# A change to a kernel

A Trainium2 kernel in raw Bass. Each change is traced through the code before it is run; then its result is given, and at the end why.

## The inputs

From the reference program:

~~~python
D_MODEL = 2048
BATCH = 1
SEQ = 256
DEPTH = 1
CHUNK = 64
Q_BLOCK = 128
HEAD_DIM = 128
D_MIX = D_MODEL
D_SB = D_MIX // 2
D_CH = D_MIX - D_SB
N_HEADS_SB = D_SB // HEAD_DIM
N_HEADS_CH = D_CH // HEAD_DIM
LEFT_CHUNKS = 8
BAND = LEFT_CHUNKS + 1
REL_CLIP = 256
N_REL = REL_CLIP + CHUNK
D_IN = 4 * D_SB + 4 * D_CH
NORM_EPS = 1e-6
NEG_BIG = -1e30
MLA_NOPE = 128
MLA_ROPE = 64
MLA_V = 128
MLA_HEADS = D_MODEL // MLA_V
MLA_Q_RANK = 768
MLA_KV_RANK = 512
MLA_QK = MLA_NOPE + MLA_ROPE
ROPE_THETA = 10000.0
SWA_HEAD_DIM = 64
SWA_HEADS = D_MODEL // SWA_HEAD_DIM
SWA_KV_HEADS = 4
SWA_GROUP = SWA_HEADS // SWA_KV_HEADS
WINDOW = 128
BLOCK = 128
REL_BUCKETS = 32
REL_MAX_DIST = 128
D_FF = 5632
CONV_WIDTH = 3
EPS = 1e-6
NEG = -1e30
MLA_IN = MLA_Q_RANK + MLA_KV_RANK + MLA_ROPE
SWA_Q = SWA_HEADS * SWA_HEAD_DIM
SWA_KV = SWA_KV_HEADS * SWA_HEAD_DIM
N_BRANCH = 2
IN_COLS = MLA_IN + SWA_Q + 2 * SWA_KV + N_BRANCH * D_MODEL
_drawn_inputs = setup_inputs
def setup_inputs(seed=0):
    out = dict(first_inputs(seed))
    for name, value in second_inputs(seed + 1).items():
        if name != "x":
            out[name + "_2"] = value
    return out
def setup_inputs(seed=0):
    import zlib
    import numpy as np
    out = dict(_drawn_inputs(seed))
    spreads = {}
    factors = {'norm_g': 6.122,
     'q_norm_g': 8.0,
     'k_norm_g': 8.0,
     'rel_bias': 8.0,
     'g_q_lat_2': 50.392,
     'g_kv_lat_2': 23.096,
     'sinks_2': 56.128,
     'conv_b_2': 200.0,
     'c_2': 3.509,
     'w_ada_2': 3.298,
     'b_ada_2': 8.0,
     'g_pre_mix_2': 8.0,
     'g_post_mix_2': 8.0,
     'w_in_2': 4.818,
     'w_uq_2': 5.144,
     'w_ukv_2': 4.839,
     'rel_bias_2': 44.38,
     'w_o_2': 4.82,
     'g_pre_ffn_2': 8.0,
     'g_post_ffn_2': 8.0,
     'w_up_2': 4.689,
     'conv_w_2': 4.679,
     'w_down_2': 4.686}
    for name, (base, spread) in spreads.items():
        noise = np.random.default_rng([zlib.crc32(name.encode()), seed]).standard_normal(out[name].shape)
        drawn = base * np.exp(spread * noise) if base else spread * noise
        out[name] = __import__('jax').numpy.asarray(drawn.astype(out[name].dtype))
    for name, factor in factors.items():
        out[name] = (out[name] * factor).astype(out[name].dtype)
    return out
~~~

## The kernel

This version passes the check below. Parts that the changes do not touch are left out, as marked.

~~~python
from contextlib import ExitStack, contextmanager
import numpy as np
import concourse.bass as bass
from concourse import mybir
F32 = mybir.dt.float32
F32R = mybir.dt.float32r
BF16 = mybir.dt.bfloat16
ALU = mybir.AluOpType
ACT = mybir.ActivationFunctionType
AX = mybir.AxisListType
ds = bass.ds
P = 128
SEQ = 256
ST = SEQ // P
D = 2048
KT = D // P
PANEL = 512
SLOTS = KT // 2
# ... lines 19 to 22 left out
HD = 128
# ... lines 24 to 27 left out
MLA_H, ROPE, Q_RANK, KV_RANK = 16, 64, 768, 512
QT, VT = Q_RANK // P, KV_RANK // P
# ... lines 30 to 37 left out
C_ADA, C_CONVB, C_CONVW = 128, 256, 384
PARAM_ROWS = [108, 96, FT * 2, FT * 2, FT * 2, FT * 2]
SH1, SC1, GT1, SH2, SC2, GT2 = range(6)
class Tally:
# ... lines 42 to 47 left out
        if self.i is not None and key in self.stride:
# ... lines 49 to 52 left out
    def ready(self, sem, k=1):
        return self._next(("ready", sem.name), k) + self.credits.get(sem.name, 0)
    def free(self, sem, k=1):
        return self._next(("free", sem.name), k)
    def skip(self, sem, k=1, what="ready"):
        self._next((what, sem.name), k)
# ... lines 59 to 64 left out
        before = dict(self.count)
# ... lines 66 to 74 left out
def block_kernel(nc, x, norm_g, w_in, q_norm_g, k_norm_g, rel_bias, w_out, c_2, w_ada_2, b_ada_2,
# ... lines 76 to 79 left out
    with ctx:
# ... lines 81 to 89 left out
        def sem(name):
            s = ctx.enter_context(nc.semaphore(name))
            semaphores[name] = s
            return s
# ... lines 94 to 97 left out
        aT_hi, aT_lo = aT[:, :, 0, :], aT[:, :, 1, :]
# ... lines 99 to 102 left out
        def rows(at, width):
            return arena[:, at:at + ST * width].rearrange("p (s n) -> p s n", s=ST)
        X = rows(0, D)
# ... lines 106 to 130 left out
        qkT = sb("qkT", [P, 2 * SEQ])
        s_sb = sb("s_sb", [P, 2, 384])
        pT = sb("pT", [P, 2, 384])
        bias = sb("bias", [P, 1024])
        cosT, sinT = [bias[:, 384 + SEQ * j:384 + SEQ * (j + 1)].rearrange("p (s n) -> p s n", s=ST) for j in range(2)]
        stage_r, tmp_r = stage[:, :, 0, :], stage[:, :, 1, :]
        krT = [qkT[:, SEQ * e:SEQ * (e + 1)] for e in range(2)]
        qrT = s_sb[:, 1, 0:SEQ]
        kv_inv = pT[:, 0, 0:SEQ]
# ... lines 140 to 145 left out
        ones = sb("ones", [P, P])
        col = sb("col", [P, 6 * P])
        mod = sb("mod", [P, 6, KT])
        silu_c = sb("silu_c", [P, KT])
        gains = sb("gains", [P, 4, KT])
# ... lines 151 to 162 left out
        PS = ctx.enter_context(nc.psum_tensor("PS", [P, 8, 512], F32))
        B_T, B_S0, B_S1, B_P, B_O = 2, 3, 4, 5, 7
        B_G = 6
        B_UP1 = 4
        B_Z = ((4, 3), (6, 5))
        table = qkT[0:BUCKETS + 1, 0:SWA_H]
        hot = pT[0:BUCKETS + 1, 0, 0:383]
        expanded = pT[0:SWA_H, 1, 0:383]
        conv_g = [s_sb[:, 0, 0:SEQ], pT[:, 0, 0:SEQ]]
        conv_u = [s_sb[:, 1, 0:SEQ], pT[:, 1, 0:SEQ]]
# ... lines 173 to 178 stand in the diff
        hi_ready, lo_ready = sem("hi_ready"), sem("lo_ready")
        chunk_used = sem("chunk_used")
        acc_ready = sem("acc_ready")
        acc_free = [sem("acc_free0"), sem("acc_free1")]
        gate_ready = sem("gate_ready")
        gates_used = sem("gates_used")
        ada_landed = [sem("ada_landed0"), sem("ada_landed1")]
# ... lines 186 to 198 left out
        act_step, dve_step, pool_step = sem("act_step"), sem("dve_step"), sem("pool_step")
        var_ready, std_ready = sem("var_ready"), sem("std_ready")
        x2_ready = sem("x2_ready")
        rows_ready = sem("rows_ready")
        rows_T = sem("rows_T")
        aT_hi_ready, aT_ready = sem("aT_hi_ready"), sem("aT_ready")
# ... lines 205 to 218 left out
        k_acc, k_out, v_acc, v_out = sem("k_acc"), sem("k_out"), sem("v_acc"), sem("v_out")
        kv_diag, kv_spread, kv_inv_ready = sem("kv_diag"), sem("kv_spread"), sem("kv_inv_ready")
        acc_zeroed, row_landed, ffn_row_landed = sem("acc_zeroed"), sem("row_landed"), sem("ffn_row_landed")
        spread_done, g_read, g_copied = sem("spread_done"), sem("g_read"), sem("g_copied")
        conv_b, conv_sum = sem("conv_b"), sem("conv_sum")
        conv_a, conv_d, conv_s, y_done = sem("conv_a"), sem("conv_d"), sem("conv_s"), sem("y_done")
        y_hi, y_ready = sem("y_hi"), sem("y_ready")
# ... lines 226 to 231 stand in the diff
        def part_of(buf, m, width):
            if width == PANEL:
                return buf[:, m % RING, :]
            if width == UQ:
                return buf[:, m % RING, 0:UQ]
            return buf[:, m % RING, :].rearrange("p (k n) -> p k n", k=2)[:, :, 0:width]
        def lat_width(m):
# ... lines 239 to 248 left out
        COLUMNS = ((0, 1), (2, 3), (4,), (5,), (6,), (7,), (), ())
# ... lines 250 to 255 left out
        N_PANELS = 16 + 4 + 3 + 1 + 4 + 4 + 4 + 4
        UQ, N_UQ, N_UKV = 4 * (HD + ROPE), 4 * QT, 4 * VT
        @block.sync
        def _(sp):
# ... lines 260 to 273 left out
            def load_chunk(w, j, c0, first=False, width=PANEL):
                load(w[2 * P * j:2 * P * (j + 1), ds(c0, width)].rearrange("(k p) n -> p k n", p=P), first)
# ... lines 276 to 280 left out
            def panel(w, c0, following, beside=None, width=PANEL):
                for slot in range(SLOTS):
                    if slot + RING < SLOTS:
                        load_chunk(w, slot + RING, c0, width=width)
# ... lines 285 to 300 left out
            for j, (a, b) in enumerate(X_PIECES):
                sp.dma_start(X[:, :, a:b], x[0, :, a:b].rearrange("(s p) n -> p s n", p=P)).then_inc(x_landed[j], 16)
# ... lines 303 to 309 left out
            def chunk_bias(h):
# ... lines 311 to 313 left out
                for q0 in (0, CHUNK):
                    first, end = 2 * P * b + CHUNK - q0, 2 * P * (b + 1)
                    src = bass.AP(rel_bias.tensor, h * N_REL, [[1, CHUNK], [1, end - first]])
                    sp.dma_start(bias[q0:q0 + CHUNK, first:end], src).then_inc(bias_landed[b], 16)
# ... lines 318 to 387 left out
            for k, (s, b) in enumerate(FINAL_ORDER):
# ... lines 389 to 393 left out
                sp.dma_start(out[0, s * P:(s + 1) * P, cols], X[:, s, cols]).then_inc(stored, 16)
            sp.wait_ge(stored, 16 * 4 * ST)
        @block.gpsimd
        def _(pool):
# ... lines 398 to 407 left out
            nc.gpsimd.memset(bias[:], NEG).then_inc(pool_step, 1)
# ... lines 409 to 436 left out
            pool.wait_ge(acc_free[1], credits["acc_free1"] + 9)
# ... lines 438 to 441 left out
            pool.wait_ge(rows_T, 8 + 8)
            for s in range(ST):
                nc.gpsimd.dma_start(X[:, s, :], x[0, s * P:(s + 1) * P, :]).then_inc(x_again, 16)
            pool.wait_ge(s_read, credits["s_read"] + N_B)
            nc.gpsimd.memset(bias[:, 0:384], 0.0).then_inc(pool_step, 1)
            pool.wait_ge(pool_step, 15)
            select(bias[:, 0:P], ALU.is_ge, 0, 1, -1, NEG).then_inc(mask_ready, 1)
            select(bias[:, 2 * P:3 * P], ALU.is_ge, 0, 1, -1, NEG).then_inc(mask_ready, 1)
            def rope(dst, src, heads, done):
# ... lines 451 to 457 left out
                nc.gpsimd.tensor_tensor(dst[:, :, 0:w], src, cosT[:, :, 0:w], ALU.mult).then_inc(pool_step, 1)
                pool.wait_ge(pool_step, T.ready(pool_step))
                nc.gpsimd.tensor_tensor(dst[:, :, 0:w], dst[:, :, 0:w], tmp_r[:, :, 0:w], ALU.add).then_inc(done, 1)
# ... lines 461 to 467 left out
            pool.wait_ge(rows_ready, 4)
            for s in range(ST):
                nc.gpsimd.dma_start(x1_dram[s * P:(s + 1) * P, :], X[:, s, :]).then_inc(x_saved, 16)
            pool.wait_ge(rope_landed, 64)
            pool.wait_ge(acc_free[1], credits["acc_free1"] + 16 + 4 + 3)
# ... lines 473 to 486 left out
            T.skip(qk_transposed, N_B, "free")
# ... lines 488 to 500 left out
            pool.wait_ge(acc_free[1], credits["acc_free1"] + 16 + 4 + 4 + 1)
            def window_bias(pair):
# ... lines 503 to 505 left out
                nc.gpsimd.dma_start(bias[:, 2 * BAND * b:2 * BAND * (b + 1)].rearrange("p (e n) -> p e n", e=2), src)\
                    .then_inc(win_landed[b], 16)
            stage_swa(0, 0)
            T.skip(bias_used, N_B, "free")
# ... lines 510 to 524 left out
            for s in range(ST):
                nc.gpsimd.dma_start(X[:, s, :], x1_dram[s * P:(s + 1) * P, :]).then_inc(x_again, 16)
            pool.wait_ge(rows_T, 8 + 8 + 8 + 5 + 8)
# ... lines 528 to 530 left out
            pool.wait_ge(rows_ready, 8)
            nc.gpsimd.dma_start(G_FFN, bass.AP(g_post_ffn_2.tensor, 0, [[0, P], [1, D]])).then_inc(ffn_row_landed, 16)
        @block.scalar
        def _(act):
            T = Tally(act, credits)
            n = [0]
            def split(width=PANEL):
                m = n[0]
                n[0] += 1
                act.wait_ge(landed[m % RING], T.ready(landed[m % RING], 16))
                act.wait_ge(chunk_used, T.free(chunk_used))
                nc.scalar.activation(part_of(w_hi, m, width), part_of(raw, m, width), ACT.Copy).then_inc(hi_ready, 1)
            for at, src in ((C_NORM, norm_g), (C_C, c_2)):
                act.dma_start(PARAM[at:at + KT, 0, :], src.rearrange("a (r n) -> (a r) n", n=P)).then_inc(norm_landed, 16)
            give(act, "qkT_full", "pT_full", "sb_qkT", "sb_w_done")
            nc.scalar.preload_act_table_set("natural_log_exp_and_others")
# ... lines 547 to 553 stand in the diff
                act.wait_ge(std_ready, T.ready(std_ready))
                r = stat[:, 8 + at:8 + at + n]
                nc.scalar.activation(r, stat[:, at:at + n], ACT.Ln).then_inc(act_step, 1)
                act.wait_ge(act_step, T.ready(act_step))
                nc.scalar.activation(r, r, ACT.Exp, scale=-0.5).then_inc(var_ready, 1)
            def columns_hi(j, dst, gain=None, shift=None, banks=B_T):
                act.wait_ge(rows_T, T.ready(rows_T))
                bank = PS[:, banks + j % 4, :]
                if gain is None:
                    last = nc.scalar.activation(dst[:, 2 * j:2 * j + 2, :], bank.rearrange("p (k t) -> p k t", k=2),
                                                ACT.Copy)
                else:
                    for k in range(2):
                        last = nc.scalar.activation(dst[:, 2 * j + k, :], bank[:, SEQ * k:SEQ * (k + 1)],
                                                    ACT.Identity, bias=shift(2 * j + k), scale=gain(2 * j + k))
                last.then_inc(aT_hi_ready, 1)
            def first_panel(*columns, out=None, **banks):
                for slot in range(SLOTS):
                    for j in COLUMNS[slot]:
                        columns_hi(j, *columns, **banks)
                    if out is not None and slot == SLOTS - 1:
                        out()
                    split()
            def after_T(kind, j=0):
                act.wait_ge(qk_transposed, T.ready(qk_transposed))
                act.wait_ge(scores_done, T.free(scores_done))
                if kind == "mla":
                    T.skip(scores_done, 1, "free")
                    nc.scalar.activation(qrT, PS[:, B_S1, 0:SEQ], ACT.Copy).then_inc(qkT_full, 1)
                    return
                if kind == "b":
                    nc.scalar.activation(qkT[:, 0:SEQ], PS[:, B_T, 0:SEQ], ACT.Copy, scale=col[:, C_QN:C_QN + 1])
                    last = nc.scalar.activation(qkT[:, SEQ:], PS[:, B_T, SEQ:], ACT.Copy, scale=col[:, C_KN:C_KN + 1])
                else:
                    w = SEQ if kind == "swa" and j else 2 * SEQ
                    last = nc.scalar.activation(qkT[:, 0:w], PS[:, B_T, 0:w], ACT.Copy)
                last.then_inc(qkT_full, 1)
            def after_S(kind, i=None, j=None):
# ... lines 592 to 596 left out
                for e in range(n):
                    if kind == "swa":
                        nc.scalar.activation(by_tile(12)[:, :, e], by_tile(4)[:, :, e], ACT.Exp,
                                             bias=sink[:, ds(i * 8 + (2 * j + e), 1)])
                    for t, (a, b) in enumerate(((0, P), (P, 384))):
                        last = nc.scalar.activation(s_sb[:, e, a:b], s_sb[:, e, a:b], ACT.Exp,
                                                    bias=smx[:, 4 + n * t + e:5 + n * t + e],
                                                    accum_out=smx[:, 8 + n * t + e:9 + n * t + e])
                last.then_inc(p_done, 1)
            def after_P(kind):
                act.wait_ge(p_transposed, T.ready(p_transposed))
                act.wait_ge(o_ready, T.free(o_ready))
                for e in range(2 if kind == "swa" else 1):
                    last = nc.scalar.activation(pT[:, e, :], PS[:, B_P + e, 0:384], ACT.Copy)
                last.then_inc(pT_full, 1)
            def squares_b(p):
                for s in range(ST):
                    act.wait_ge(acc_free[s], T.ready(acc_free[s]))
                    for j in range(PANEL // HD):
                        nc.scalar.activation(full[:, 0:HD], QKV_B[:, s, ds(p * PANEL + j * HD, HD)], ACT.Square,
                                             accum_out=mean_b[:, s, ds(p * (PANEL // HD) + j, 1)]).then_inc(act_step, 1)
                        act.wait_ge(act_step, T.ready(act_step))
            def sb_T():
                act.wait_ge(sb_transposed, T.ready(sb_transposed))
                act.wait_ge(sb_zdone, T.free(sb_zdone))
                nc.scalar.activation(qkT[:, 0:SEQ], PS[:, B_T, 0:SEQ], ACT.Copy, scale=float(HD ** -0.5))
                nc.scalar.activation(qkT[:, SEQ:], PS[:, B_T, SEQ:], ACT.Copy).then_inc(sb_qkT, 1)
            def sb_Z(b):
# ... lines 625 to 632 left out
                for e, w in ((0, SEQ), (1, P)):
                    last = nc.scalar.activation(s_sb[:, e, 0:w], s_sb[:, e, 0:w], ACT.Ln, bias=1.0)
                last.then_inc(sb_ln, 1)
            def sb_C(b):
# ... lines 637 to 639 left out
                nc.scalar.activation(pT[:, 1, 0:P], PS[:, B_Z[b][1], 0:P], ACT.Exp).then_inc(sb_w_done, 1)
# ... lines 641 to 647 left out
            def copy_out(dst, chunks=SLOTS, row_scale=None):
                for s in range(ST):
                    products(s, chunks)
                    d = dst(s)
                    nc.scalar.activation(d, PS[:, s, 0:d.shape[-1]], ACT.Copy,
                                         scale=row_scale(s) if row_scale else 1.0).then_inc(acc_free[s], 1)
            def gate(func, gates=GATES[1], row_scale=None):
# ... lines 655 to 657 left out
                for s in range(ST):
                    products(s)
                    nc.scalar.activation(gates[:, s, :], PS[:, s, :], func,
                                         scale=row_scale(s) if row_scale else 1.0).then_inc(acc_free[s], 1)
# ... lines 662 to 753 left out
            def x1_squares(p):
                for s in range(ST):
                    act.wait_ge(acc_free[s], T.ready(acc_free[s]))
# ... lines 757 to 775 left out
            for slot in range(SLOTS):
                if slot == SLOTS - 1:
                    for s in range(ST):
                        products(s)
                        nc.scalar.activation(KR[:, s, :], PS[:, s, LAT - 2 * PANEL - ROPE:LAT - 2 * PANEL], ACT.Copy)
                        nc.scalar.activation(LATR[:, s, 2 * PANEL:LAT], PS[:, s, 0:LAT - 2 * PANEL], ACT.Copy)\
                            .then_inc(acc_free[s], 1)
# ... lines 783 to 795 left out
            for g in range(4):
                for k in range(QT):
# ... lines 798 to 806 left out
                    if g == 0 and k < 4:
                        part, s = divmod(k, ST)
                        act.wait_ge(acc_free[s], 1 + 16 + 4 + 3)
# ... lines 810 to 833 left out
            T.skip(acc_ready, 4)
            T.skip(chunk_used, 4 * SLOTS)
# ... lines 836 to 849 left out
            first_panel(aT_hi, out=first_squares)
# ... lines 851 to 855 left out
            def x2_square(j):
                s, half = j // 2, j % 2
                act.wait_ge(x2_ready, j + 1)
                square(X[:, s, 1024 * half:1024 * (half + 1)], squares[:, 2 * s + half:2 * s + half + 1])
# ... lines 860 to 876 left out
            def cross(b, bank, parts=(0, 1)):
                if b == 0 and 1 in parts:
                    act.wait_ge(chunk_used, T.ready(chunk_used, SLOTS))
                for k in parts:
                    last = nc.scalar.activation(halves[b][k], PS[:, bank + 2 * k, SEQ:2 * SEQ], ACT.Copy)
                last.then_inc(conv_b, 1)
            def taps(pair, b, summed=None):
                act.wait_ge(conv_sum, summed or T.ready(conv_sum))
                act.wait_ge(y_done, T.free(y_done))
                for k, (dst, tile) in enumerate(((conv_g[b], pair), (conv_u[b], pair + FT))):
                    last = nc.scalar.activation(dst, halves[b][k], ACT.Identity,
                                                bias=col[:, ds(tile + C_CONVB, 1)],
# ... lines 889 to 893 left out
            def y_split(kt, slot):
                nc.scalar.activation(aT_hi[:, slot, :], YT[:, ds(kt, 1), :].rearrange("p a t -> p (a t)"),
                                     ACT.Copy).then_inc(y_hi, 1)
            def up_panel(before, odd, last=False):
                for slot in range(SLOTS):
# ... lines 899 to 901 left out
                    if slot < 2:
                        cross(slot, (0 if odd else B_UP1) + slot)
                    if slot in (4, 5):
                        silu(slot - 4)
                        if last:
                            y_split(slot - 4, slot - 4)
                    if last and slot == 6:
                        act.wait_ge(spread_done, 3)
                        nc.scalar.activation(ADA_GT2, PS[:, 0:4, :].rearrange("p b n -> p (b n)"), ACT.Copy)\
                            .then_inc(g_copied, 1)
# ... lines 912 to 918 stand in the diff
                up_panel(i * 4 + 2, False)
            up_panel(40, True, last=True)
            for b in range(2):
                cross(b, B_UP1 + b, (1,))
            split()
            for b in range(2):
                taps(42 + b, b, credits["conv_sum"] + FT + 2)
# ... lines 926 to 952 left out
            for k, (s, b) in enumerate(BY_PE):
                act.wait_ge(fin_sum, k + 1)
                nc.scalar.activation(X[:, s, PANEL * b:PANEL * (b + 1)], PS[:, 4 * s + b, :],
                                     ACT.Copy).then_inc(fin_act, 1)
        @block.vector
        def _(dve):
            T = Tally(dve, credits)
            n = [0]
            def split(width=PANEL):
                m = n[0]
                n[0] += 1
                dve.wait_ge(hi_ready, T.ready(hi_ready))
                nc.vector.tensor_tensor(part_of(w_lo, m, width), part_of(raw, m, width),
                                        part_of(w_hi, m, width).bitcast(F32), ALU.subtract).then_inc(lo_ready, 1)
            def link(ins):
                ins.then_inc(dve_step, 1)
                dve.wait_ge(dve_step, T.ready(dve_step))
# ... lines 970 to 976 left out
            def gated(s, squares=False):
                if squares:
                    dve.wait_ge(gate_ready, T.ready(gate_ready))
                else:
                    dve.wait_ge(acc_free[s], T.ready(acc_free[s]))
                if s == 0:
                    T.skip(acc_ready)
                else:
                    T.skip(chunk_used, SLOTS)
            def copy_out(dst, chunks=SLOTS):
                for s in range(ST):
                    products(s, chunks)
                    d = dst(s)
                    nc.vector.tensor_copy(d, PS[:, s, 0:d.shape[-1]]).then_inc(acc_free[s], 1)
            def scaled_out(dst):
                for s in range(ST):
                    products(s)
                    nc.vector.tensor_scalar(dst(s), PS[:, s, :], stat[:, 8 + s:9 + s], None, ALU.mult)\
                        .then_inc(acc_free[s], 1)
# ... lines 996 to 1001 left out
            def ada(acc, half, kt):
# ... lines 1003 to 1007 left out
                nc.vector.scalar_tensor_tensor(out=part, in0=ada_raw[:, j, :], scalar=silu_c[:, ds(kt, 1)],
                                               in1=part, op0=ALU.mult, op1=ALU.add).then_inc(ada_done, 1)
# ... lines 1010 to 1016 left out
            def mod_sums(part, bank):
# ... lines 1018 to 1021 left out
                nc.vector.tensor_tensor(mod[:, part, :], total, col[:, C_ADA + KT * part:C_ADA + KT * (part + 1)],
                                        ALU.add).then_inc(mod_ready, 1)
                T.skip(mod_ready)
            def gain(j, g, part):
                dve.wait_ge(mod_ready, T.ready(mod_ready, 0))
                nc.vector.scalar_tensor_tensor(out=gains[:, j, :], in0=mod[:, part, :], scalar=1.0,
                                               in1=col[:, g:g + KT], op0=ALU.add, op1=ALU.mult).then_inc(mod_ready, 1)
# ... lines 1029 to 1043 left out
            def row_mean(s, parts):
# ... lines 1045 to 1047 left out
                nc.vector.tensor_scalar(v, v, 1.0 / D, EPS, ALU.mult, ALU.add).then_inc(std_ready, 1)
# ... lines 1049 to 1051 left out
            def diagonals(at, n=ST):
# ... lines 1053 to 1055 left out
                last.then_inc(rows_ready, 2)
            def columns_lo(j, dst, hi, gain=None, shift=None, banks=B_T):
                dve.wait_ge(aT_hi_ready, T.ready(aT_hi_ready))
                bank = PS[:, banks + j % 4, :]
                if gain is not None and shift is None:
# ... lines 1061 to 1064 left out
                    last.then_inc(aT_ready, 1)
                    T.skip(aT_ready)
                    return
                if gain is not None:
                    dve.wait_ge(aT_ready, T.ready(aT_ready, 0))
# ... lines 1070 to 1073 left out
                    bank = full
                nc.vector.tensor_tensor(dst[:, 2 * j:2 * j + 2, :], bank.rearrange("p (k t) -> p k t", k=2),
                                        hi[:, 2 * j:2 * j + 2, :].bitcast(F32), ALU.subtract).then_inc(aT_ready, 1)
# ... lines 1077 to 1081 left out
            def first_panel(beside, *columns, out=None, **banks):
                for slot in range(SLOTS):
                    for j in COLUMNS[slot]:
                        columns_lo(j, *columns, **banks)
                    if out is not None and slot == SLOTS - 1:
                        out()
                    split()
                    beside(slot)
            def softmax(kind, scale, i=None, j=None):
# ... lines 1091 to 1119 left out
                if kind == "swa":
                    nc.vector.scalar_tensor_tensor(
                        out=smx[:, 4:8].rearrange("p (t e) -> p t e", t=ST), in0=top, scalar=-1.0,
                        in1=minus_sink[:, :, ds(i * 8 + 2 * j, 2)], op0=ALU.mult, op1=ALU.min).then_inc(nm_full, 1)
                else:
                    nc.vector.tensor_scalar(smx[:, 4:6], smx[:, 0:2], -1.0, None, ALU.mult).then_inc(nm_full, 1)
# ... lines 1126 to 1143 left out
            def stage_b(h):
# ... lines 1145 to 1147 left out
                nc.vector.tensor_tensor(stage[:], src, r, ALU.mult).then_inc(stage_full, 1)
# ... lines 1149 to 1214 left out
            nc.vector.tensor_copy(expanded, PS[0:SWA_H, B_S0, 0:383]).then_inc(win_ready, 1)
# ... lines 1216 to 1219 left out
            nc.vector.tensor_scalar(v, v, 1.0 / HD, EPS, ALU.mult, ALU.add).then_inc(mean_b_ready, 1)
# ... lines 1221 to 1269 left out
            nc.vector.nop().then_inc(rows_ready, 2)
            OUTP = dict(**DP, **ADA)
            dve.wait_ge(acc_zeroed, 2)
            def add_out(c0):
                dve.wait_ge(x_again, 32)
                for s in range(ST):
                    products(s)
                    nc.vector.tensor_tensor(X[:, s, ds(c0, PANEL)], X[:, s, ds(c0, PANEL)], PS[:, s, :],
                                            ALU.add).then_inc(acc_free[s], 1)
# ... lines 1279 to 1370 left out
            def gate_mla(p):
                for s in range(ST):
                    gated(s)
                    o = QO(s, p)
                    last = nc.vector.tensor_tensor(o, o, GATES[1][:, s, :].rearrange("p (h n) -> p h n", h=4), ALU.mult)
                last.then_inc(gates_used, 1)
            for s in range(ST):
                T.skip(acc_free[s], 4 + 4 + 4)
# ... lines 1379 to 1384 left out
            def gate_swa(p):
                for s in range(ST):
                    gated(s)
                    o = QS[:, s, ds(p * PANEL, PANEL)]
                    link(nc.vector.tensor_tensor(o, o, GATES[1][:, s, :], ALU.mult))
                    o = o.rearrange("p (h n) -> p h n", h=4)
                    last = nc.vector.tensor_tensor(o, o, QO(s, p), ALU.add)
# ... lines 1392 to 1402 left out
            nc.vector.nop().then_inc(rows_ready, 2)
            def o_slot(slot):
                ada_piece(ADA_SH2[1], 0, slot, 8)
                if slot in (3, 6):
# ... lines 1407 to 1410 left out
                    nc.vector.tensor_tensor(B_MIX[:, cols], PS[:, B_G:B_G + 2, :].rearrange("p b n -> p (b n)"),
                                            B_MIX[:, cols], ALU.add).then_inc(g_read, 1)
                    dve.wait_ge(g_read, half + 1)
                    link(nc.vector.tensor_tensor(G_MIX[:, cols], B_MIX[:, cols], G_MIX[:, cols], ALU.mult))
            def o_out(i, rows=range(ST)):
                cols = slice(PANEL * i, PANEL * (i + 1))
                for s in rows:
                    gated(s, squares=True)
                    nc.vector.tensor_tensor(MIX[:, s, cols], PS[:, 2 * (i % 2) + s, :], G_MIX[:, cols],
                                            ALU.mult).then_inc(acc_free[s], 1)
            dve.wait_ge(acc_zeroed, 5)
            first_panel(o_slot, aT_lo, aT_hi, out=lambda: o_out(0))
# ... lines 1423 to 1432 left out
            def residual(s):
                inverse_rms(s, 1)
                dve.wait_ge(acc_free[s], 1 + N_PANELS)
                for half in range(2):
                    cols = slice(1024 * half, 1024 * (half + 1))
                    nc.vector.scalar_tensor_tensor(out=X[:, s, cols], in0=MIX[:, s, cols], scalar=stat[:, 8 + s:9 + s],
                                                   in1=X[:, s, cols], op0=ALU.mult, op1=ALU.add).then_inc(x2_ready, 1)
            dve.wait_ge(x_again, 64)
            for s in range(ST):
                row_mean(s, 4)
                o_out(3, [s])
                residual(s)
            split()
            mod_columns(SH2)
# ... lines 1447 to 1452 stand in the diff
                for k in parts:
                    last = nc.vector.tensor_tensor(halves[b][k], PS[:, bank + 2 * k, 0:SEQ], halves[b][k], ALU.add)
                last.then_inc(conv_sum, 1)
            def taps(pair, b):
                dve.wait_ge(conv_a, T.ready(conv_a))
                for tap, shift in ((1, 1), (0, 2)):
                    for k, (dst, tile) in enumerate(((conv_g[b], pair), (conv_u[b], pair + FT))):
                        last = nc.vector.scalar_tensor_tensor(
                            out=dst[:, shift:SEQ], in0=halves[b][k][:, 0:SEQ - shift],
                            scalar=col[:, ds(tile + (C_CONVW + P * tap), 1)], in1=dst[:, shift:SEQ],
                            op0=ALU.mult, op1=ALU.add)
                    if tap:
                        link(last)
                last.then_inc(conv_d, 1)
            def product(pair, b):
                dve.wait_ge(conv_s, T.ready(conv_s))
                nc.vector.tensor_tensor(YT[:, ds(pair, 1), :].rearrange("p a t -> p (a t)"), conv_g[b], conv_u[b],
                                        ALU.mult).then_inc(y_done, 1)
            def y_split(kt, slot):
                dve.wait_ge(y_hi, T.ready(y_hi))
                nc.vector.tensor_tensor(aT_lo[:, slot, :], YT[:, ds(kt, 1), :].rearrange("p a t -> p (a t)"),
                                        aT_hi[:, slot, :].bitcast(F32), ALU.subtract).then_inc(y_ready, 1)
            def up_panel(before, odd, kt=None, last=False):
                for slot in range(SLOTS):
# ... lines 1477 to 1480 left out
                    if last and slot == 7:
                        for b in range(2):
                            sums(b, B_UP1 + b, (0,))
                    if slot in (1, 2):
                        sums(slot - 1, (0 if odd else B_UP1) + slot - 1)
                    if slot in (3, 4):
                        taps(before + (slot - 3), slot - 3)
                    if slot in (5, 6):
# ... lines 1489 to 1496 stand in the diff
                up_panel(i * 4, True, i * 2)
                up_panel(i * 4 + 2, False, i * 2 + 1)
            with T.loop(2, **UP) as i:
                up_panel(i * 4 + 32, True)
                up_panel(i * 4 + 34, False)
            up_panel(40, True, last=True)
            for b in range(2):
                sums(b, B_UP1 + b, (1,))
# ... lines 1505 to 1521 left out
            link(nc.vector.tensor_tensor(G_FFN, ADA_GT2, G_FFN, ALU.mult))
# ... lines 1523 to 1535 left out
            def gained(s, b):
                dve.wait_ge(bank_squared, 4 * s + b + 1)
                nc.vector.tensor_tensor(H_FFN[:, s, PANEL * b:PANEL * (b + 1)], PS[:, 4 * s + b, :],
                                        G_FFN[:, PANEL * b:PANEL * (b + 1)], ALU.mult).then_inc(h_ready, 1)
            def mean_square(s):
                dve.wait_ge(bank_squared, 4 * s + 4)
                v = stat[:, s:s + 1]
                link(nc.vector.tensor_reduce(v, squares[:, 4 * s:4 * s + 4], AX.X, ALU.add))
                nc.vector.tensor_scalar(v, v, 1.0 / D, EPS, ALU.mult, ALU.add).then_inc(std_ready, 1)
            def final(s, b):
                cols = slice(PANEL * b, PANEL * (b + 1))
                nc.vector.scalar_tensor_tensor(out=X[:, s, cols], in0=H_FFN[:, s, cols], scalar=stat[:, 8 + s:9 + s],
                                               in1=X[:, s, cols], op0=ALU.mult, op1=ALU.add).then_inc(fin_ready, 1)
# ... lines 1549 to 1561 left out
            nc.vector.tensor_scalar(diag[:, 1, :], ident[:], stat[:, 9:10], None, ALU.mult).then_inc(fin_diag, 1)
# ... lines 1563 to 1568 left out
        def _(pe):
# ... lines 1570 to 1573 left out
            def three(dst, a_hi, a_lo, w_h, w_l, first, last):
                passes = ((a_hi, w_h), (a_hi, w_l), (a_lo, w_h))
                for j, (l, r) in enumerate(passes):
                    mm = pe.matmul(dst, l, r, start=first and j == 0, stop=last and j == 2)
                return mm
            def chunk(slot, kts, a_hi=None, a_lo=None, width=PANEL, k0=0, bank=0, wait=True):
# ... lines 1580 to 1585 left out
                for s in range(ST):
                    if slot == 0 and wait:
                        pe.wait_ge(acc_free[s], T.free(acc_free[s]))
                    for k in range(2):
                        kt = 2 * slot + k
                        mm = three(PS[:, bank + s, 0:width], a_hi[:, k0 + kt, s * P:(s + 1) * P], a_lo[:, k0 + kt, s * P:(s + 1) * P],
                                   wh[:, k, 0:width], wl[:, k, 0:width], kt == 0, kt == kts - 1)
                    if slot == kts // 2 - 1 and s == 0:
                        mm.then_inc(acc_ready, 1)
                mm.then_inc(chunk_used, 1)
            def row_by_row(slots, bank):
                at = [(n[0] + j) % RING for j in range(len(slots))]
                n[0] += len(slots)
                for s in range(ST):
                    for slot, m in zip(slots, at):
# ... lines 1601 to 1604 left out
                        for k in range(2):
                            kt = 2 * slot + k
                            mm = three(PS[:, bank + s, :], aT_hi[:, kt, s * P:(s + 1) * P], aT_lo[:, kt, s * P:(s + 1) * P],
                                       wh[:, k, :], wl[:, k, :], False, kt == KT - 1)
                        if s == 1:
                            mm.then_inc(chunk_used, 1)
                        elif slot == SLOTS - 1:
                            mm.then_inc(acc_ready, 1)
            def keep_busy(n, bank):
                for _ in range(n):
                    pe.transpose(PS[:, bank, 0:P], ident[:], ident[:])
            def transpose_group(j, src, scale=None, banks=B_T):
                for k in range(2):
                    for s in range(ST):
                        dst = PS[:, banks + j % 4, SEQ * k + P * s:SEQ * k + P * (s + 1)]
                        if scale is None:
                            tr = pe.transpose(dst, src(s, 2 * j + k), ident[:])
                        else:
                            tr = pe.matmul(dst, src(s, 2 * j + k), diag[:, scale(2 * j + k) + s, :], start=True,
                                           stop=True)
                tr.then_inc(rows_T, 1)
            def first_panel(src, scale=None, banks=B_T, step=None):
                def plain(slot, columns):
                    columns(slot + 1)
                    chunk(slot, KT)
                step = step or plain
                pe.wait_ge(rows_ready, T.ready(rows_ready, 2))
                base = T.ready(aT_ready, 8) - 8
                for j in range(4):
                    transpose_group(j, src, scale, banks)
                for slot in range(SLOTS):
                    step(slot, lambda n: pe.wait_ge(aT_ready, base + n))
                    if slot < 4:
                        transpose_group(slot + 4, src, scale, banks)
            def spread(acc, bank, parts):
                for b, part in enumerate(parts):
                    mm = pe.matmul(PS[:, bank + b, :], ones[:], acc[:, PANEL * part:PANEL * (part + 1)], start=True,
                                   stop=True)
                mm.then_inc(spread_done, 1)
# ... lines 1644 to 1648 left out
            def ada_reduce(acc):
                for k in range(KT):
                    mm = pe.matmul(PS[:, B_O, k:k + 1], acc[:, P * k:P * (k + 1)], ones[:, 0:1], start=True, stop=True)
                mm.then_inc(ada_cols, 1)
# ... lines 1653 to 1664 left out
            def mla_S(i, j):
# ... lines 1666 to 1669 left out
                for t in range(ST):
# ... lines 1671 to 1673 left out
                    mm = pe.matmul(dst, qrT[:, P * t:P * (t + 1)], krT[j % 2][:, 0:P * (t + 1)], start=False, stop=True)
                mm.then_inc(scores_done, 1)
            def head_S(kind):
                pe.wait_ge(qkT_full, T.ready(qkT_full))
                pe.wait_ge(s_read, T.free(s_read))
                for e in range(2 if kind == "swa" else 1):
                    p0, p1 = (SWA_D * e, SWA_D * (e + 1)) if kind == "swa" else (0, P)
                    for t in range(ST):
                        dst = PS[:, B_S0 + e, P * t:P * t + P * (t + 1)]
                        mm = pe.matmul(dst, qkT[p0:p1, P * t:P * (t + 1)], qkT[p0:p1, SEQ:SEQ + P * (t + 1)],
                                       start=True, stop=True)
                mm.then_inc(scores_done, 1)
# ... lines 1686 to 1692 left out
            def head_O(kind, v, heads=1, w=HD):
                pe.wait_ge(pT_full, T.ready(pT_full))
                pe.wait_ge(o_done, T.free(o_done))
                for e in range(heads):
# ... lines 1697 to 1699 left out
                    mm = pe.matmul(dst, pT[:, e, 2 * P:3 * P], v(1), start=False, stop=True)
                mm.then_inc(o_ready, 1)
# ... lines 1702 to 1724 left out
            def sb_O(h):
# ... lines 1726 to 1730 left out
                pe.matmul(PS[:, B_O, HD:2 * HD], pT[:, 1, 0:P], v(1), start=False, stop=True).then_inc(sb_o_ready, 1)
# ... lines 1732 to 1739 left out
            base = T.ready(aT_ready, 8) - 8
# ... lines 1741 to 1744 left out
            for slot in range(SLOTS):
                pe.wait_ge(aT_ready, base + slot + 1)
# ... lines 1747 to 1755 left out
            pe.matmul(PS[0:SWA_H, B_S0, 0:383], table, hot, start=True, stop=True).then_inc(win_cols, 1)
# ... lines 1757 to 1805 left out
            pe.wait_ge(acc_free[0], 1 + 16)
            pe.wait_ge(acc_free[1], 1 + 16)
# ... lines 1808 to 1823 left out
            base = T.ready(aT_ready, 5) - 5
            for slot in range(SLOTS):
                chunk(slot, KT)
                if slot < 5:
                    if slot == 4:
                        pe.wait_ge(aT_ready, base + 1)
                    transpose_group(slot, lambda s, k: LATR[:, s, P * k:P * (k + 1)])
            pe.wait_ge(aT_ready, base + 5)
# ... lines 1832 to 1835 left out
            def columns_pair(bank, m, offsets, kt, first, last):
                for e, at in enumerate(offsets):
                    w_h, w_l = w_hi[:, m, at:at + HD], w_lo[:, m, at:at + HD]
                    for j, (l, r) in enumerate(((w_h, latT_hi), (w_h, latT_lo), (w_l, latT_hi))):
                        mm = pe.matmul(PS[:, bank, SEQ * e:SEQ * (e + 1)], l, r[:, kt, :], start=first and e == 0 and j == 0,
                                       stop=last and j == 2, skip_group_check=True)
                return mm
            def rows_of(dst, s, m, cols, kt, first, last):
# ... lines 1844 to 1846 left out
                for j, (l, r) in enumerate(((latT_hi, w_h), (latT_hi, w_l), (latT_lo, w_h))):
                    mm = pe.matmul(dst.rearrange("p (h n) -> p h n", h=4), l[:, kt, own], r, start=first and j == 0,
                                   stop=last and j == 2, skip_group_check=True)
                return mm
            for g in range(4):
                for kt in range(QT):
# ... lines 1853 to 1856 left out
                    for a in range(2):
                        if first:
                            pe.wait_ge(q_out, 3 * g + a - 2) if g else pe.wait_ge(acc_free[a], T.free(acc_free[a], 0) + 1)
                        mm = columns_pair(a, m, [(HD + ROPE) * (2 * a + e) for e in range(2)], kt, first, last)
                        if last:
                            mm.then_inc(q_acc, 1)
                    if first and g:
                        pe.wait_ge(q_out, 3 * g)
                    for s in range(ST):
                        mm = rows_of(PS[:, 2, SEQ * s:SEQ * (s + 1)], s, m, (HD + ROPE, HD), kt, first and s == 0, last)
                    mm.then_inc(chunk_used, 1)
# ... lines 1868 to 1871 left out
                    if (g, kt) == (1, 1):
                        pe.wait_ge(kv_diag, 1)
                        for s in range(ST):
                            mm = pe.matmul(PS[:, 3, P * s:P * (s + 1)], ones[:], diag[:, s, :], start=True, stop=True)
                        mm.then_inc(kv_spread, 1)
            pe.wait_ge(kv_inv_ready, 1)
            for g in range(4):
                for kt in range(VT):
# ... lines 1880 to 1883 left out
                    for a in range(2):
                        if first:
                            pe.wait_ge(k_out, 2 * g + a - 1) if g else pe.wait_ge(q_out, 10 + a)
                        mm = columns_pair(a, m, [2 * HD * (2 * a + e) for e in range(2)], QT + kt, first, last)
                        if last:
                            mm.then_inc(k_acc, 1)
                    for s in range(ST):
                        if first:
                            pe.wait_ge(v_out, 2 * g + s - 1) if g else pe.wait_ge(q_out, 12)
                        mm = rows_of(PS[:, 2 + s, :], s, m, (2 * HD, HD), QT + kt, first, last)
                        if last and s == 0:
                            mm.then_inc(v_acc, 1)
                    mm.then_inc(chunk_used, 1)
# ... lines 1897 to 1900 left out
            ada_transpose(ADA_SH2[0], B_UP1)
# ... lines 1902 to 1912 left out
            keep_busy(20, B_G)
            def o_step(slot, columns):
                columns(slot + 1)
                chunk(slot, KT)
                if slot in (2, 5):
# ... lines 1918 to 1921 left out
                    spread(ADA_GT1, B_G, (0, 1) if slot == 2 else (2, 3))
            first_panel(lambda s, k: QS[:, s, P * k:P * (k + 1)], step=o_step)
            for p in range(1, 3):
                for slot in range(SLOTS):
                    chunk(slot, KT, bank=2 * (p % 2), wait=p > 1)
            for slot in range(SLOTS - 3):
                chunk(slot, KT, bank=2)
# ... lines 1929 to 1931 left out
            def up_chunk(slot, odd, columns=None):
                m = n[0] % RING
                n[0] += 1
                pe.wait_ge(lo_ready, T.ready(lo_ready))
                wh = w_hi[:, m, :].rearrange("p (k n) -> p k n", k=4)
                wl = w_lo[:, m, :].rearrange("p (k n) -> p k n", k=4)
                bank = (B_UP1 if odd else 0) + 2 * (slot % 2)
                kt = 4 * (slot // 2)
                def wide(e, k):
                    pe.matmul(PS[:, bank + e, :], wh[:, k, P * e:P * (e + 1)], aT[:, kt + k, :, :], start=kt + k == 0,
                              stop=False)
                def narrow(e, k):
                    return pe.matmul(PS[:, bank + e, 0:SEQ], wl[:, k, P * e:P * (e + 1)], aT[:, kt + k, 0, :],
                                     start=False, stop=kt + k == KT - 1)
                if slot == 0:
                    T.free(conv_sum)
                    pe.wait_ge(conv_sum, T.free(conv_sum))
                for k in range(4):
                    if columns is not None and k % 2 == 0:
                        columns(2 * (slot // 2) + k // 2 + 1)
                    for e in range(2):
                        wide(e, k)
# ... lines 1954 to 1964 stand in the diff
                        up_chunk(slot, odd)
            for slot in range(SLOTS):
                up_chunk(slot, True)
                if slot == 4:
                    pe.wait_ge(ada_done, credits["ada_done"] + 64 + 96 + 32)
                    pe.wait_ge(conv_sum, credits["conv_sum"] + FT - 2)
                    spread(ADA_GT2, 0, range(4))
            def down(j, at, s, half, first, last, used=False):
                for c in range(2):
                    cols = slice(PANEL * c, PANEL * (c + 1))
                    mm = three(PS[:, 4 * s + 2 * half + c, :], aT_hi[:, j, s * P:(s + 1) * P],
                               aT_lo[:, j, s * P:(s + 1) * P], w_hi[:, at, cols], w_lo[:, at, cols], first, last)
                    if last:
                        mm.then_inc(down_done, 1)
                if used:
                    mm.then_inc(chunk_used, 1)
# ... lines 1981 to 2013 left out
            for b in (2, 3):
                pe.wait_ge(h_ready, 4 + b + 1)
                pe.matmul(PS[:, 4 + b, :], ident[:], X[:, 1, PANEL * b:PANEL * (b + 1)], start=True, stop=False)
            pe.wait_ge(fin_diag, 1)
            for b in (2, 3):
                pe.matmul(PS[:, 4 + b, :], diag[:, 1, :], H_FFN[:, 1, PANEL * b:PANEL * (b + 1)], start=False,
# ... lines 2020 to 2056 left out
~~~

## The check

Each version is built for the chip and then run in the instruction-level simulator with its race detector on. The run must end, and the outputs must be finite and agree with the reference within bounds. A version can fail by a data race, a semaphore race, a deadlock, NaN or inf, wrong values, a read of memory that it has not written, or a refusal by the build. The simulator fills memory that was never written with NaN and refuses most reads of bytes that still belong to an earlier tile.

## Change 1, to the kernel above

~~~diff
--- before.py
+++ after.py
@@ -173,6 +173,9 @@
         halves = [[bias[:, 2 * SEQ * b + SEQ * k:2 * SEQ * b + SEQ * (k + 1)] for k in range(2)] for b in range(2)]
         diag = stage[:, :, :, :].rearrange("p a b n -> p (a b) n")
         full = s_sb[:, :, :].rearrange("p a b -> p (a b)")[:, 0:512]
+        scaled = [full, qkT[:, :]]
+        r_row = pT[:, 0, 0:SEQ]
+        B_R = 2
         x1_dram = nc.dram_tensor("x1_rows", (SEQ, D), F32, kind="Internal").ap()
         win_dram = nc.dram_tensor("window_bias", (SWA_H, TOEP), F32, kind="Internal").ap()
         landed = [sem(f"landed{i}") for i in range(RING)]
@@ -226,6 +229,7 @@
         down_done, bank_squared, h_ready, fin_ready = (
             sem("down_done"), sem("bank_squared"), sem("h_ready"), sem("fin_ready"))
         fin_diag, fin_sum, fin_act = sem("fin_diag"), sem("fin_sum"), sem("fin_act")
+        r_spread, col_scaled = sem("r_spread"), sem("col_scaled")
         def give(eng, *names):
             for name in names:
                 eng.nop().then_inc(semaphores[name], credits[name])
@@ -547,7 +551,7 @@
             def square(src, total):
                 width = src.shape[-1]
                 dst = s_sb[:, :, :].rearrange("p a b -> p (a b)")[:, 0:width] if width <= Q_RANK else \
-                    PS[:, B_S1:B_S1 + 2, :].rearrange("p b n -> p (b n)")[:, 0:width]
+                    PS[:, 0:2, :].rearrange("p b n -> p (b n)")[:, 0:width]
                 nc.scalar.activation(dst, src, ACT.Square, accum_out=total).then_inc(act_step, 1)
                 act.wait_ge(act_step, T.ready(act_step))
             def root(at, n=ST):
@@ -912,7 +916,15 @@
                     if last and slot == 7:
                         for b in range(2):
                             cross(b, B_UP1 + b, (0,))
-            first_panel(aT_hi, lambda k: gains[:, 1, k:k + 1], lambda k: mod[:, SH2, k:k + 1], banks=B_UP1)
+            for slot in range(SLOTS):
+                for j in COLUMNS[slot]:
+                    act.wait_ge(col_scaled, j + 1)
+                    for k in range(2):
+                        last = nc.scalar.activation(aT_hi[:, 2 * j + k, :], scaled[j % 2][:, SEQ * k:SEQ * (k + 1)],
+                                                    ACT.Identity, bias=mod[:, SH2, 2 * j + k:2 * j + k + 1])
+                    last.then_inc(aT_hi_ready, 1)
+                split()
+            T.skip(rows_T, 8)
             with T.loop(10, **{k: 4 * v for k, v in LANDED.items()}, free_chunk_used=16,
                         ready_chunk_used=16, ready_conv_sum=4, free_y_done=4, ready_conv_d=4) as i:
                 up_panel(i * 4, True)
@@ -1447,6 +1459,29 @@
             mean(2, [D], 2)
             inverse_rms(2)
             diagonals(2)
+            def scaled_columns(j):
+                dve.wait_ge(rows_T, 8 + 8 + 8 + 5 + 8 + j + 1)
+                if j > 1:
+                    dve.wait_ge(aT_ready, T.ready(aT_ready, 0))
+                bank = PS[:, B_UP1 + j % 4, :]
+                for k in range(2):
+                    last = nc.vector.scalar_tensor_tensor(
+                        out=scaled[j % 2][:, SEQ * k:SEQ * (k + 1)], in0=bank[:, SEQ * k:SEQ * (k + 1)],
+                        scalar=gains[:, 1, 2 * j + k:2 * j + k + 1], in1=r_row, op0=ALU.mult, op1=ALU.mult)
+                last.then_inc(col_scaled, 1)
+            def shifted_lo(j):
+                dve.wait_ge(aT_hi_ready, T.ready(aT_hi_ready))
+                for k in range(2):
+                    last = nc.vector.scalar_tensor_tensor(
+                        out=aT_lo[:, 2 * j + k, :], in0=scaled[j % 2][:, SEQ * k:SEQ * (k + 1)],
+                        scalar=mod[:, SH2, 2 * j + k:2 * j + k + 1], in1=aT_hi[:, 2 * j + k, :].bitcast(F32),
+                        op0=ALU.add, op1=ALU.subtract)
+                last.then_inc(aT_ready, 1)
+                T.skip(aT_ready)
+            dve.wait_ge(r_spread, 1)
+            link(nc.vector.tensor_copy(r_row, PS[:, B_R, 0:SEQ]))
+            scaled_columns(0)
+            scaled_columns(1)
             split()
             def sums(b, bank, parts=(0, 1)):
                 dve.wait_ge(conv_b, T.ready(conv_b))
@@ -1489,8 +1524,12 @@
                         product(before + (slot - 5), slot - 5)
                     if slot in (0, 7) and kt is not None:
                         ada(ADA_GT2, slot // 7, kt)
-            first_panel(lambda slot: None, aT_lo, aT_hi, lambda k: gains[:, 1, k:k + 1], lambda k: mod[:, SH2, k:k + 1],
-                        banks=B_UP1)
+            for slot in range(SLOTS):
+                for j in COLUMNS[slot]:
+                    shifted_lo(j)
+                    if j + 2 < 8:
+                        scaled_columns(j + 2)
+                split()
             dve.wait_ge(ffn_row_landed, 32)
             UP = dict(ready_hi_ready=16, ready_conv_b=4, ready_conv_a=4, ready_dve_step=4, ready_conv_s=4)
             with T.loop(8, **UP, ready_ada_landed0=32, ready_ada_landed1=32, ready_ada_done=4) as i:
@@ -1954,11 +1993,24 @@
                     for e in range(2):
                         mm = narrow(e, k)
                 mm.then_inc(chunk_used, 1)
-            keep_busy(38, B_G)
-            pe.wait_ge(acc_free[0], 1 + N_PANELS)
-            pe.wait_ge(acc_free[1], 1 + N_PANELS)
-            first_panel(lambda s, k: X[:, s, P * k:P * (k + 1)], lambda k: 0, B_UP1,
-                        lambda slot, columns: up_chunk(slot, False, columns))
+            def x2_columns(j):
+                transpose_group(j, lambda s, k: X[:, s, P * k:P * (k + 1)], None, B_UP1)
+            keep_busy(16, B_G)
+            pe.wait_ge(x2_ready, 4)
+            for j in range(3):
+                x2_columns(j)
+            keep_busy(8, 0)
+            pe.wait_ge(rows_ready, T.ready(rows_ready, 2))
+            for s in range(ST):
+                mm = pe.matmul(PS[:, B_R, P * s:P * (s + 1)], ones[:], diag[:, s, :], start=True, stop=True)
+            mm.then_inc(r_spread, 1)
+            x2_columns(3)
+            keep_busy(10, 0)
+            base = T.ready(aT_ready, 8) - 8
+            for slot in range(SLOTS):
+                up_chunk(slot, False, lambda n: pe.wait_ge(aT_ready, base + n))
+                if slot < 4:
+                    x2_columns(slot + 4)
             with T.loop(10, ready_lo_ready=16, free_conv_sum=4) as i:
                 for odd in (True, False):
                     for slot in range(SLOTS):
~~~

### Trace

1. Hunks in order.
 - Names: `scaled = [full, qkT[:, :]]`, `r_row = pT[:, 0, 0:SEQ]`, `B_R = 2`.
 - Semaphores `r_spread`, `col_scaled`.
 - ACT `square`: its wide destination moves from banks B_S1, B_S1+1 (4, 5) to `PS[:, 0:2, :]`.
 - ACT first up panel: waits `col_scaled`, reads `scaled`, writes aT_hi, increments `aT_hi_ready`, then `T.skip(rows_T, 8)`.
 - DVE: `scaled_columns` and `shifted_lo`; the r_row copy from bank 2; two columns prepared before `split()`; the panel loop is rewritten.
 - PE: keep_busy 38 becomes 16 (bank 6), 8 (bank 0) and 10 (bank 0). The waits on `acc_free` go. Plain transposes of X come after `x2_ready` 4, and an `ones` by `diag` product goes into bank 2.

2. New operands. `scaled_columns` has one PSUM input, an SBUF row and a [P,1] SBUF scalar. `shifted_lo` has only SBUF inputs. Each is 256 columns starting at partition 0, so these are legal for VectorE. The bank 2 product is 128 by 128 per s and fills columns 0:256 of one bank.

3. Arithmetic. `ones` transposed times diag(r) puts r[t] in every partition, so r_row[p, t] = r[t]. Transposed X times gain times r, plus shift, equals the old result in which the diagonal was the moving operand. The low part is (scaled + shift) − hi. Values hold.

4. Buffers. Is qkT, pT or s_sb still in use? PE's attention reads precede rows_T and r_spread in PE program order, and matmuls complete in program order, so DVE's waits cover them. Later conv_g/conv_u writes by ACT sit behind `conv_sum`, which DVE increments after its last scaled column. `scaled_columns(2)` overwrites `full` after `shifted_lo(0)` waited for `aT_hi_ready`, so ACT has read it, and `wait_ge(aT_ready, ...)` covers DVE's own read. `link` covers r_row.

5. Counts. rows_T stands at 8+8+8+5+8 = 37 before this panel, the number the pool also waits for. Column j waits 38+j. PE issues groups 0, 1, 2, 3, then 4..7, so the last is 45. aT_ready rises by 8, as `base` expects, and ACT skips the 8 rows_T.

6. Deadlock? `scaled_columns(5)` stands before the second split of the DVE loop and needs group 5, which PE issues after `up_chunk(1)`. That chunk needs the low half of up slot 1. Row 1 of `o_out(3, ...)` cannot finish before all eight splits of the o panel; with the three splits that stand before the first panel's loop of eight, the `split()` after the residual loop and the one after `scaled_columns(1)` are up slots 1 and 2. Hence the loop's own splits begin at slot 3. First trip: shifted 0, scaled 2, shifted 1, scaled 3, split 3. Next: scaled 4 needs `up_chunk(0)`, which needs aT_ready 2: met. Scaled 5 needs `up_chunk(1)`: met. Scaled 6 needs `up_chunk(2)`, with aT_ready 4 and split 2: both done. Scaled 7 needs `up_chunk(3)` and split 3: done. Slots 6 and 7 carry no columns. No cycle appears.

7. Reuse of transpose banks. Group 4 overwrites bank 4 after `up_chunk(0)` saw aT_ready 1 and 2, and so after `scaled_columns(0)` read it. Group 5 into bank 5 is likewise covered. Groups 6 and 7 follow a wait for aT_ready 4.

8. The removed `acc_free` waits. `x2_ready` 4 follows, on DVE, the residual's own `dve.wait_ge(acc_free[s], 1 + N_PANELS)`, so the reads of banks 2 and 3 are complete before bank 2 is written again.

9. Does anything on DVE after `x2_ready` still read banks 4 to 6? `mod_columns(SH2)` lies there, and its bank is in left-out lines. Group 3, into bank 7, is kept behind `rows_ready`. The printed lines do not settle banks 4 to 6.

10. Who else touches banks 0 and 1 now? `x2_square(j)` runs `act.wait_ge(x2_ready, j + 1)` and squares 1024 columns. Since 1024 > Q_RANK = 768, the destination is `PS[:, 0:2, :]`, both banks in full. Trip j=0 needs x2_ready 1 and comes after `o_out(2)` read banks 0 and 1, which precedes it on DVE. The last trip, j=3 (s=1, half=1), starts when x2_ready reaches 4.

11. PE's side: `keep_busy(16, B_G)`, then `pe.wait_ge(x2_ready, 4)`, three `x2_columns` with no wait inside, then `keep_busy(8, 0)`, whose transposes write `PS[:, 0, 0:P]`. Only afterwards comes `pe.wait_ge(rows_ready, T.ready(rows_ready, 2))`. So the same value, x2_ready = 4, releases both ACT's fourth square into banks 0 and 1 and PE's writes to bank 0.

12. Is there another link? The square increments `act_step`, which PE does not wait for here; ACT's square does not wait for rows_T. The chain square → mean → root → diagonals → rows_ready would order them, but PE's wait on it comes after the 8 transposes. The 12 transposes in between delay PE but order nothing. Before the change, keep_busy used bank 6 while the squares used banks 4 and 5, so they were disjoint. The Trainium skill's PSUM page says TensorE and ScalarE on one bank × quadrant at the same time is a collision, whatever the columns. Here even the bytes overlap: columns 0:128 of bank 0.

13. The next uses of bank 0: `keep_busy(10, 0)` and `up_chunk(0)` come after rows_ready and so after every square. The junk written is never read, so values would survive; the fault is the unordered pair of writes.

14. Weighing: buffers, counts and progress close. The certain gap is `keep_busy(8, 0)` against the last wide square on bank 0, with no semaphore between them. The forecast is a data race; a pass would need the detector to judge by simulated overlap alone.

Verdict before the run: it fails with a data race (chance of passing: 17 in 100).

### Result

The version failed with a data race.

~~~text
PsumBankConflict: PSUM bank conflict (core 0): PE WRITE(PS) and the earlier Activation WRITE(PS) both use PSUM bank 0, partitions 0-31, and nothing orders them: the earlier instruction is Activation instruction #891 and engine PE is only synchronized with Activation instructions through #888.
Prior Instruction I-4049 : ACT Activation wait:S[x2_ready]>=4 out=[dt.float32@PS_set:[[4096, 128], [1, 1024]], dt.float32@squares_set+3:[[8, 128], [1, 1]]] in=[dt.float32@arena_set+3072:[[19584, 128], [1, 1024]], 0, 1, 0] func=ActivationFunctionType.Square  update:S[act_step]++1
Current Instruction I-12850 :  PE Matmult out=[dt.float32@PS_set:[[4096, 128], [1, 128]]] in=[dt.float32@ident_set:[[128, 128], [1, 128]], dt.float32@ident_set:[[128, 128], [1, 128]]] start_tensor_calc=True stop_tensor_calc=True is_transpose=True tile_size=(128, 128) tile_position=(0, 0) 
~~~

## Trying a fix

Steps 10 to 12 found this fault. Activation #891 is the square released by x2_ready>=4, over `PS[:, 0:2, :]`; I-12850 is a transpose of `keep_busy(8, 0)`, with PE synchronized only through Activation #888. The warm-up needs a bank disjoint from the squares and groups 0 to 2; `B_R` is one.

~~~diff
--- before.py
+++ after.py
@@ -2000,5 +2000,5 @@
             for j in range(3):
                 x2_columns(j)
-            keep_busy(8, 0)
+            keep_busy(8, B_R)
             pe.wait_ge(rows_ready, T.ready(rows_ready, 2))
             for s in range(ST):
~~~

Bank 2 is outside the square's banks 0 and 1 and outside groups 0 to 2 in banks 4 to 6. Its `o_out(3, ...)` reads finish before `x2_ready` reaches 4, and the spread product later overwrites the junk with `start=True` on PE itself. `keep_busy(10, 0)` stays behind `rows_ready`. No count changes. The remaining risk is a second fault hidden behind the first, chiefly the bank of `mod_columns(SH2)`; a pass is likelier. Chance of passing: 84 in 100.

The patched version passed the check.

The run confirms that with the filler in `B_R` no unordered pair remains that the check reports, and it clears the doubt about `mod_columns(SH2)` for this run; the patched version was not run on a chip. The patch cures the fault: it adds no wait and gives up no part of the change. Moving the filler behind the `rows_ready` wait would also cure it.

## Why change 1 failed

The rule that decides the case comes from the Trainium skill's PSUM page and from the message: two engines on one bank × quadrant must be ordered, whatever the columns. Before the change, the bank choice kept the filler clear of the squares, and the `rows_ready` wait in `first_panel` kept the transposes into banks 4 and 5 behind them. If the two overlap on a chip, the page gives PSUM_COLLISION, status 1004.

The trace in hindsight. The forecast was right, and steps 10 to 12 decided it. Step 6 rests partly on left-out lines, for which split feeds which slot; step 10 on those that call `x2_square` and `o_out(2)`, though the message confirms the wait at 4. Step 9 left banks 4 to 6 open; the patched version keeps those transposes where they were, and the check finds no conflict there. It also keeps the squares in banks 0 and 1, and `keep_busy(10, 0)` in bank 0 behind `rows_ready`, which bears out step 13.

To carry over. When two engines use one PSUM bank, be it only for scratch output or filler, check that a wait orders their accesses, one way or the other, unless they lie in different quadrants; being released by the same semaphore value orders nothing.
